# A change to a kernel

A Trainium2 kernel in raw Bass. Each change is traced through the code before it is run; then its result is given, and at the end why.

## The inputs

From the reference program:

~~~python
D_MODEL = 1024
BATCH = 1
SEQ = 256
DEPTH = 1
DEC_BATCH = 8
DEC_SEQ = 1
PAST_LEN = 2048
PAGE_SIZE = 128
POOL_WIDTH = D_MODEL // 2
POOL_GROUPS = 4
POOL_GROUP_DIM = POOL_WIDTH // POOL_GROUPS
POOL_WINDOWS = (2, 4, 8, 16)
POOL_HIST = max(POOL_WINDOWS) - 1
MLSTM_WIDTH = D_MODEL - POOL_WIDTH
MLSTM_HEADS = 4
HEAD_DIM = MLSTM_WIDTH // MLSTM_HEADS
CHUNK = 128
MIX_WIDTH = POOL_WIDTH + MLSTM_WIDTH
IN_COLS = POOL_WIDTH + 4 * MLSTM_WIDTH + 2 * MLSTM_HEADS
N_EXPERTS = 32
TOP_K = 4
D_FF = D_MODEL
SWIGLU_ALPHA = 1.702
SWIGLU_LIMIT = 7.0
MOE_BLOCK = 128
PLE_DIM = 256
DN_ALPHA = (2 * DEPTH) ** 0.25
DN_BETA = (8 * DEPTH) ** -0.25
LN_EPS = 1e-5
F32 = jnp.float32
kernel_name = 'hybrid_pool_mlstm_moe_deepnorm_step'
_drawn_inputs = setup_inputs
def setup_inputs(seed: int = 0) -> dict:
    key = jax.random.key(seed)
    ks = jax.random.split(key, 27)
    def nrm(k, shape, s):
        return s * jax.random.normal(k, shape, F32)
    H, dh = MLSTM_HEADS, HEAD_DIM
    return {
        'x_prompt': nrm(ks[0], (BATCH, SEQ, D_MODEL), 1.0),
        'x_sample': nrm(ks[1], (DEC_BATCH, DEC_SEQ, D_MODEL), 1.0),
        'state_pool': nrm(ks[2], (DEPTH, DEC_BATCH, POOL_HIST, POOL_WIDTH), 1.0),
        'state_mlstm_C': nrm(ks[3], (DEPTH, DEC_BATCH, H, dh, dh), 0.1),
        'state_mlstm_n': nrm(ks[4], (DEPTH, DEC_BATCH, H, dh), 0.1),
        'state_mlstm_m': nrm(ks[5], (DEPTH, DEC_BATCH, H), 0.5),
        'p_prompt': nrm(ks[6], (DEPTH, BATCH, SEQ, PLE_DIM), 1.0),
        'p_sample': nrm(ks[7], (DEPTH, DEC_BATCH, DEC_SEQ, PLE_DIM), 1.0),
        'w_in': nrm(ks[8], (DEPTH, D_MODEL, IN_COLS), D_MODEL ** -0.5),
        'b_i': nrm(ks[9], (DEPTH, H), 0.1),
        'b_f': jax.random.uniform(ks[10], (DEPTH, H), F32, 3.0, 6.0),
        'w_pool': nrm(ks[11], (DEPTH, POOL_GROUPS, POOL_GROUP_DIM, POOL_GROUP_DIM), POOL_GROUP_DIM ** -0.5),
        'pool_scale': 1.0 + nrm(ks[12], (DEPTH, POOL_WIDTH), 0.1),
        'mh_g': 1.0 + nrm(ks[13], (DEPTH, MLSTM_WIDTH), 0.1),
        'w_out': nrm(ks[14], (DEPTH, MIX_WIDTH, D_MODEL), DN_BETA * MIX_WIDTH ** -0.5),
        'ln1_g': 1.0 + nrm(ks[15], (DEPTH, D_MODEL), 0.1),
        'ln1_b': nrm(ks[16], (DEPTH, D_MODEL), 0.02),
        'w_router': nrm(ks[17], (DEPTH, D_MODEL, N_EXPERTS), D_MODEL ** -0.5),
        'b_router': nrm(ks[18], (DEPTH, N_EXPERTS), 0.01),
        'w_mlp1': nrm(ks[19], (DEPTH, N_EXPERTS, D_MODEL, 2 * D_FF), D_MODEL ** -0.5),
        'b_mlp1': nrm(ks[20], (DEPTH, N_EXPERTS, 2 * D_FF), 0.02),
        'w_mlp2': nrm(ks[21], (DEPTH, N_EXPERTS, D_FF, D_MODEL), DN_BETA * D_FF ** -0.5),
        'b_mlp2': nrm(ks[22], (DEPTH, N_EXPERTS, D_MODEL), 0.02),
        'ln2_g': 1.0 + nrm(ks[23], (DEPTH, D_MODEL), 0.1),
        'ln2_b': nrm(ks[24], (DEPTH, D_MODEL), 0.02),
        'w_ple': nrm(ks[25], (DEPTH, PLE_DIM, D_MODEL), DN_BETA * PLE_DIM ** -0.5),
        'w_ple_gate': nrm(ks[26], (DEPTH, D_MODEL, D_MODEL), D_MODEL ** -0.5),
    }
def setup_inputs(seed=0):
    import zlib
    import numpy as np
    out = dict(_drawn_inputs(seed))
    spreads = {}
    factors = {'b_router': 3.347, 'b_mlp1': 8.0, 'b_mlp2': 6.29, 'ln2_b': 2.974}
    for name, (base, spread) in spreads.items():
        noise = np.random.default_rng([zlib.crc32(name.encode()), seed]).standard_normal(out[name].shape)
        drawn = base * np.exp(spread * noise) if base else spread * noise
        out[name] = __import__('jax').numpy.asarray(drawn.astype(out[name].dtype))
    for name, factor in factors.items():
        out[name] = (out[name] * factor).astype(out[name].dtype)
    return out
~~~

## The kernel

This version passes the check below. Parts that the changes do not touch are left out, as marked.

~~~python
from contextlib import ExitStack
import numpy as np
import concourse.bass as bass
from concourse import mybir
F32 = mybir.dt.float32
BF16 = mybir.dt.bfloat16
I32 = mybir.dt.int32
U32 = mybir.dt.uint32
ALU = mybir.AluOpType
ACT = mybir.ActivationFunctionType
AX = mybir.AxisListType
P = 128
D = 1024
KD = D // P
SEQ = 256
SAMPLES = 8
TOK = SEQ + SAMPLES
CHUNKS = [(0, P), (P, P), (SEQ, SAMPLES)]
# ... lines 19 to 22 left out
STATES = SAMPLES * HEADS
EXPERTS = 32
TOPK = 4
FF = 1024
PLE = 256
BLOCK = 64
PASSES = -(-TOK // BLOCK)
STEP = 4
BUFFERS = STEP
TABLE = PASSES * EXPERTS + 2 * STEP
# ... lines 33 to 37 left out
SLOTS = 16
SLOT = 2048
UNITS = 12
FIRST = 4
# ... lines 42 to 48 stand in the diff
C_HIST = C_EXP + EXPERTS
C_CNT = C_HIST + 4 * SAMPLES
C_RANK = C_CNT + 4 * 16
C_HALF = C_RANK + 3 * TOPK
C_LIM = C_HALF + 1
C_BLK = C_LIM + 4
C_EPS = C_BLK + PASSES
# ... lines 56 to 58 left out
C_END = C_KIND + 2
def constants():
# ... lines 61 to 64 left out
    t[:, C_BEFORE:C_BEFORE + P] = p[:, None] < p[None, :]
# ... lines 66 to 68 left out
    for g, w in enumerate(WINDOWS):
        for b in range(SAMPLES):
            t[b * HIST + HIST + 1 - w:(b + 1) * HIST, C_HIST + g * SAMPLES + b] = 1.0
        t[:, C_CNT + 16 * g:C_CNT + 16 * g + 16] = w / np.minimum(np.arange(16) + 1, w)
    for c, (t0, _) in enumerate(CHUNKS):
        for k in range(TOPK):
            t[:, C_RANK + TOPK * c + k] = TOPK * (t0 + p) + k - FAR
    t[:, C_HALF] = 2 * FAR + p // BLOCK
    t[:, C_LIM:C_LIM + 4] = BLOCK * np.arange(1, 5)
    t[:, C_BLK:C_BLK + PASSES] = FAR - BLOCK * np.arange(PASSES)
# ... lines 79 to 84 left out
def build(nc, consts, x_prompt, x_sample, state_pool, state_C, state_n, state_m, p_prompt, p_sample,
# ... lines 86 to 89 left out
    with ExitStack() as ctx:
        def sb(name, shape, dt=F32):
            return ctx.enter_context(nc.sbuf_tensor(name, shape, dt))
        sems = {}
        def sem(name):
            if name not in sems:
                sems[name] = ctx.enter_context(nc.semaphore(name))
            return sems[name]
        ctx.enter_context(nc.allow_non_contiguous_dma(reason="gate columns and small states"))
        ring = sb("ring", [P, SLOTS, SLOT])
        cst = sb("cst", [P, C_END])
        xreg = sb("xreg", [P, 3 * D])
        lnreg = sb("lnreg", [P, 2 * D])
        proj = sb("proj", [P, TILES, TOK])
        xT = sb("xT", [P, KD, TOK])
        mixT = sb("mixT", [P, KD, TOK])
        wgate = sb("wgate", [P, KD, 2 * HEADS])
        wpool = sb("wpool", [P, 4, P])
        hist_mix = sb("hist_mix", [P, D])
        hist = hist_mix[:, 0:4 * P]
        bias_parts = sb("bias_parts", [3 * EXPERTS, 3 * FF], BF16)
        window = sb("window", [P, 2, 16 + SEQ])
        small = sb("small", [P, 160])
        srow = sb("srow", [STATES, 7, HD])
        scol = sb("scol", [P, 4, STATES])
        stat = sb("stat", [P, 64])
        bank = [ctx.enter_context(nc.psum_tensor(f"bank{b}", [P, 512], F32)) for b in range(8)]
        ident = cst[:, C_ID:C_ID + P]
        ones = cst[:, C_ONES:C_ONES + P]
        eps = cst[:, C_EPS:C_EPS + 1]
        xtok = xreg[:, :].rearrange("p (c d) -> p c d", c=3)
        ktok = xreg[:, 0:1024].rearrange("p (c h d) -> p c h d", c=2, h=HEADS)
# ... lines 122 to 134 left out
        gates = sb("gates", [2 * HEADS, TOK])
# ... lines 136 to 149 left out
        brout = sb("brout", [1, EXPERTS])
# ... lines 151 to 163 left out
        scq = sb("scq", [P, STATES])[:, :]
        s_spread = small[0:2 * HEADS, 54:86]
        ukeep = sb("ukeep", [P, 4, HIST + SAMPLES])
        urow = sb("urow", [HIST + SAMPLES, 4 * P])
        SMALL_OUTS = 4
        Cfin = window[:, :, :].rearrange("p a t -> p (a t)")[:, 0:512].rearrange("p (h d) -> p h d", h=HEADS)
        mix2 = hist_mix[0:SAMPLES, :]
# ... lines 171 to 184 left out
        logits = part(EXPERTS)
        top = part(8)
        gate4 = part(3 * TOPK).rearrange("p (c k) -> p c k", c=3)
# ... lines 188 to 193 stand in the diff
        pos_table = part(3 * TABLE).rearrange("p (c n) -> p c n", c=3)
        val_table = part(6 * TABLE).rearrange("p (c n v) -> p c n v", c=3, v=2)
        mask = part(3 * EXPERTS).rearrange("p (c e) -> p c e", c=3)
        assert off[0] <= T_O * TOK
# ... lines 198 to 203 left out
        assert off[0] <= TILES * TOK
# ... lines 205 to 208 left out
        sel = sb("sel", [3 * EXPERTS, 2, BLOCK], BF16)
        egate = sb("egate", [P, BUFFERS])
        erow = sb("erow", [P, BUFFERS], U32)
        idx8 = sb("idx8", [P, 8], U32)
        extra = sb("extra", [P, 1], I32)
        wrout = sb("wrout", [P, KD, EXPERTS])
        x1T = xT
        q_row = nc.dram_tensor("q_row", (STATES, HD), F32).ap()
        k_row = nc.dram_tensor("k_row", (STATES, HD), F32).ap()
        ff_rows = nc.dram_tensor("ff_rows", (TOK * TOPK * 2, 512), F32).ap()
# ... lines 219 to 233 left out
        def ff_sum(c):
            return slots(10 + 2 * c, 2, 4096).rearrange("p (k d) -> p k d", k=TOPK)
# ... lines 236 to 240 left out
        before = [2 if s < 4 else 1 if s < 10 else 0 for s in range(SLOTS)]
        @block.sync
        def _(sp):
# ... lines 244 to 246 left out
            def load_block(b):
                col = COLUMNS_IN[b]
                for half in range(2):
                    s = 2 * b + half
                    sp.dma_start(ring[:, s, :].rearrange("p (k n) -> p k n", k=4),
                                 w_in[0, 512 * half:512 * half + 512, col:col + 512]
                                 .rearrange("(k p) n -> p k n", p=P)).then_inc(sem(f"slot{s}"), 16)
# ... lines 254 to 263 left out
            def load_w_out(s):
                sp.wait_ge(sem("tile_ps"), 4 * (s // 2) + 4)
                sp.dma_start(ring[:, s, :].rearrange("p (k n) -> p k n", k=2),
                             w_out[0, 256 * s:256 * s + 256, :].rearrange("(k p) n -> p k n", p=P))\
                  .then_inc(sem(f"slot{s}"), 16)
# ... lines 269 to 281 left out
            def load_unit(e, j, u):
                s = slot_of(UNITS * j + u)
                sp.dma_start(unit_place(s, u), unit_weights(e, u)).then_inc(sem(f"slot{s}"), 16)
            for n in range(UNITS * STEP):
                s = slot_of(n)
                if n < UNITS:
                    if s < 10:
                        sp.wait_ge(sem("tile_ps"), 4 * (s // 2) + 4)
                    if s == 8:
# ... lines 291 to 293 left out
                        sp.dma_start(xtok[0:SAMPLES, 2, :], x_sample[:, 0, :]).then_inc(sem("x_again"), 16)
                    if s == 10:
                        sp.wait_ge(sem("hT_ps"), 2)
                        sp.dma_start(lnreg[:, 0:D], ln1_g.partition_broadcast(P).rearrange("p o d -> p (o d)"))\
                          .then_inc(sem("ln1_in"), 16)
                        sp.wait_ge(sem("cfin_ps"), 2)
                        sp.dma_start(lnreg[:, D:2 * D], ln1_b.partition_broadcast(P).rearrange("p o d -> p (o d)"))\
                          .then_inc(sem("ln1_in"), 16)
# ... lines 302 to 305 left out
                elif n < SLOTS:
                    sp.wait_ge(sem("mix_ps"), 5)
                else:
                    sp.wait_ge(sem("units_used"), n - SLOTS + 1)
                load_unit(n // UNITS, n // UNITS, n % UNITS)
            def load_body(e, done):
                for n in range(UNITS * STEP):
                    sp.wait_ge(sem("units_used"), done + (n - SLOTS + 1))
                    load_unit(e + n // UNITS, n // UNITS, n % UNITS)
            bodies = EXPERTS // STEP
            with sp.Fori(1, bodies) as i:
                load_body(i * STEP, i * (STEP * UNITS))
            sp.wait_ge(sem("passes_ready"), 1)
            npass = sp.value_load(extra[0:1, 0:1], min_val=0, max_val=PASSES - 1) + 1
            with sp.If(npass > 1):
                with sp.Fori(1, npass) as b:
                    with sp.Fori(0, bodies) as i:
                        load_body(i * STEP, b * (EXPERTS * UNITS) + i * (STEP * UNITS))
            sp.nop()
            used = npass * (EXPERTS * UNITS)
# ... lines 326 to 355 stand in the diff
                for half in range(2):
                    sp.wait_ge(sem("y_done"), 2 * i + half + 1)
# ... lines 358 to 363 left out
        def _(pe):
            pe.wait_ge(sem("cst_in"), 16)
            for g in range(6):
                c, half = g // 2, g % 2
                n = CHUNKS[c][1]
# ... lines 369 to 377 left out
            for k in range(KD):
                last = pe.matmul(bank[6][0:2 * HEADS, 0:TOK], wgate[:, k, :], xT[:, k, :],
                                 start=(k == 0), stop=(k == KD - 1))
            last.then_inc(sem("gates_ps"), 1)
            pe.wait_ge(sem("hist_in"), 16)
            for g in range(4):
                last = pe.matmul(bank[7][:, g * SAMPLES:(g + 1) * SAMPLES], hist[0:SAMPLES * HIST, g * P:(g + 1) * P],
# ... lines 385 to 387 left out
            def project(t):
# ... lines 389 to 392 left out
                for k in range(KD):
                    s = 2 * b + k // 4
                    if j == 0 and k % 4 == 0:
                        pe.wait_ge(sem(f"slot{s}"), 16)
# ... lines 397 to 446 left out
            pe.matmul(bank[7][:, 28:32], ones[0:HEADS, :], ddiag, start=True, stop=True).then_inc(sem("gcol_ps"), 1)
# ... lines 448 to 478 left out
            pe.matmul(bank[6][:, 0:STATES], ones[0:STATES, :], sdiag, start=True, stop=True).then_inc(sem("sbc_ps"), 1)
# ... lines 480 to 511 left out
            memory(1, bank[4], bank[3][:, 16:20]).then_inc(sem("mem_ps"), 1)
            project(19)
            pe.wait_ge(sem("pool_done"), 4)
            for g in range(4):
                last = pe.transpose(bank[7][0:HIST + SAMPLES, g * P:(g + 1) * P], ukeep[:, g, :], ident)
            last.then_inc(sem("cfin_ps"), 1)
            def mix(c, banks, ks, halves=range(2)):
                t0, n = CHUNKS[c]
                for half in halves:
                    for k in ks:
                        w = ring[:, k // 2, :].rearrange("p (k n) -> p k n", k=2)
                        last = pe.matmul(banks[half][0:n, :], mixT[:, k, t0:t0 + n],
                                         w[:, k % 2, half * 512:half * 512 + 512], start=(k == 0), stop=(k == KD - 1))
                    if ks[-1] == KD - 1:
                        last.then_inc(sem("mix_ps"), 1)
            def router(i):
                c = ORDER[i]
                t0, n = CHUNKS[c]
                for half in range(2):
# ... lines 531 to 535 left out
                        kk = 4 * half + k
                        last = pe.transpose(bank[6 + half][:, k * P:k * P + n],
                                            xtok[0:n, c, kk * P:(kk + 1) * P], ident[0:n, 0:n])
                    last.then_inc(sem("x1T_ps"), 1)
                if i == 0:
                    pe.wait_ge(sem("wrout_in"), 32)
                else:
                    pe.wait_ge(sem("logits_done"), i)
                pe.wait_ge(sem("x1T_done"), 2 * i + 2)
                pe.matmul(bank[4][0:n, 0:EXPERTS], ones[0:1, 0:n], brout[:, :], start=True, stop=False)
                for k in range(KD):
                    last = pe.matmul(bank[4][0:n, 0:EXPERTS], x1T[:, k, t0:t0 + n], wrout[:, k, :],
                                     start=False, stop=(k == KD - 1))
                last.then_inc(sem("logits_ps"), 1)
            for s in range(4):
                pe.wait_ge(sem(f"slot{s}"), 32)
            pe.wait_ge(sem("tile_act"), 12)
            first, second = (bank[0], bank[1]), (bank[2], bank[5])
            mix(0, first, range(4))
# ... lines 555 to 557 left out
            mix(1, second, range(4))
# ... lines 559 to 562 left out
            mix(0, first, range(4, KD))
# ... lines 564 to 573 left out
            for k in range(KD):
                w = ring[:, k // 2, :].rearrange("p (k n) -> p k n", k=2)
                for q in range(4):
                    last = pe.matmul(bank[3][32 * q:32 * q + SAMPLES, 0:256], mixT[:, k, SEQ:TOK],
                                     w[:, k % 2, 256 * q:256 * q + 256], start=(k == 0), stop=(k == KD - 1))
            last.then_inc(sem("mix_ps"), 1)
            pe.wait_ge(sem("hT_done"), 2)
            mix(1, second, range(4, KD), range(0, 1))
            router(0)
# ... lines 583 to 599 stand in the diff
                for c, (_, n) in enumerate(CHUNKS):
                    for h in range(2):
# ... lines 602 to 608 left out
            def expert(n, j):
# ... lines 610 to 617 left out
                for k in range(KD):
                    u = UNITS * j + k
                    s = slot_of(u)
                    pe.wait_ge(sem(f"slot{s}"), i4 * 12 + 16 * (before[s] + landings(u)))
                    for q in range(2):
                        for t in range(2):
                            col = FF * t + 512 * q
                            last = pe.matmul(bank[q][BLOCK * t:BLOCK * (t + 1), :], xgT[:, k % 4, k // 4, :],
                                             ring[:, s, col:col + 512], start=False, stop=(k == KD - 1))
# ... lines 627 to 640 left out
                for k in range(8):
                    u = UNITS * j + 8 + k // 2
                    s = slot_of(u)
                    if k % 2 == 0:
                        pe.wait_ge(sem(f"slot{s}"), i4 * 12 + 16 * (before[s] + landings(u)))
# ... lines 646 to 657 left out
            npass = pe.value_load(extra[0:1, 0:1], min_val=0, max_val=PASSES - 1) + 1
            with pe.Fori(0, npass * EXPERTS, STEP) as n:
                for j in range(STEP):
                    expert(n + j, j)
            pe.wait_ge(sem("out_done"), npass * EXPERTS + 1)
            pe.wait_ge(sem("xg_done"), npass * (3 * EXPERTS) + 3)
            pe.wait_ge(sem("ple_in"), 64)
            for c, (t0, n) in enumerate(CHUNKS):
# ... lines 666 to 668 left out
                last.then_inc(sem("pT_ps"), 1)
            pT = ring[:, 9, 768:768 + 2 * TOK].rearrange("p (k n) -> p k n", k=2)
# ... lines 671 to 676 stand in the diff
                t0, n = CHUNKS[c]
                for half in range(2):
                    g = 2 * i + half
                    if g >= 2:
                        pe.wait_ge(sem("ple_done"), g - 1)
                    for k in range(2):
                        last = pe.matmul(bank[4 + half][0:n, :], pT[:, k, t0:t0 + n],
                                         wple_sb[:, k, half * 512:half * 512 + 512], start=(k == 0), stop=(k == 1))
                    last.then_inc(sem("ple_ps"), 1)
            def turn_x2(i):
                c = LAST_ORDER[i]
                n = CHUNKS[c][1]
                for half in range(2):
                    g = 2 * i + half
                    pe.wait_ge(sem("ln2_ready"), g + 1)
                    if g >= 2:
                        pe.wait_ge(sem("x2T_done"), g - 1)
                    for k in range(4):
                        kk = 4 * half + k
                        last = pe.transpose(bank[6 + half][:, k * P:k * P + n],
                                            xtok[0:n, c, kk * P:(kk + 1) * P], ident[0:n, 0:n])
                    last.then_inc(sem("x2T_ps"), 1)
            def gates_half(i, half):
                c = LAST_ORDER[i]
# ... lines 701 to 706 stand in the diff
                last.then_inc(sem("gate_ps"), 1)
# ... lines 708 to 728 stand in the diff
        def _(dve):
            counts = {}
            def step(ins, name="dve_chain"):
                counts[name] = counts.get(name, 0) + 1
                ins.then_inc(sem(name), 1)
                dve.wait_ge(sem(name), counts[name])
            TT = dve.tensor_tensor
            TS = dve.tensor_scalar
            STT = dve.scalar_tensor_tensor
            def over(col, shape):
                return col.to_broadcast(shape)
            for g in (0, 2, 4):
                c = g // 2
                t0, n = CHUNKS[c]
                dve.wait_ge(sem("xT_ps"), g + 1)
                dve.tensor_copy(xT[:, 0:4, t0:t0 + n], bank[g][:, :].rearrange("p (k t) -> p k t", k=4)[:, :, 0:n])\
# ... lines 745 to 855 left out
            dve.engine_nop().then_inc(sem("vtok_done"), 1)
# ... lines 857 to 900 left out
            step(TT(den, bank[3][:, 12:16], sc1, ALU.mult))
            step(TT(den, den, bank[3][:, 8:12], ALU.add), "num_done")
            head(1, hout[:, 1], den)
            mix_heads(0)
            step(TT(CT, CT, dec_b.unsqueeze(2).to_broadcast([P, HEADS, P]), ALU.mult))
            step(TT(CT, CT, bank[4][:, :].rearrange("p (h d) -> p h d", h=HEADS), ALU.add))
            step(TT(nstate, nstate, dec_b, ALU.mult))
            step(TT(nstate, nstate, bank[3][:, 16:20], ALU.add), "ct_ready")
            dve.wait_ge(sem("scq_ps"), 1)
            step(TS(srow[:, SCQ, :], bank[7][0:STATES, 0:P], s_col[S_SC], None, ALU.mult))
            step(STT(srow[:, SY, :], srow[:, SV, :], s_col[S_QK], srow[:, SCQ, :], ALU.mult, ALU.add))
            step(STT(s_col[S_T], s_col[S_DEN], -1.0, s_col[S_DEN], ALU.mult, ALU.max))
            step(TT(s_col[S_T], s_col[S_T], s_col[S_EMT], ALU.max))
# ... lines 914 to 927 left out
            def layer_norm(i, c, n, name):
                x = xtok[0:n, c, :]
                halves = [slice(0, 512), slice(512, 1024)]
                dve.wait_ge(sem("dve_chain"), counts["dve_chain"])
                step(dve.bn_aggr(ln_mv[0:n, :], ln_bn[0:n, :]), name + "_mv")
                for s in halves:
                    more(STT(x[:, s], x[:, s], ln_mv[0:n, 0:1], lnreg[0:n, s], ALU.subtract, ALU.mult))
                dve.wait_ge(sem(name + "_rstd"), i + 1)
                step(dve.reciprocal(ln_rstd[0:n, :], ln_rstd[0:n, :]))
                for h, s in enumerate(halves):
                    more(STT(x[:, s], x[:, s], ln_rstd[0:n, :], lnreg[0:n, D + 512 * h:D + 512 * h + 512],
                             ALU.mult, ALU.add), name + "_ready")
            def half_stats(n, half, x):
                more(dve.bn_stats(ln_bn[0:n, 6 * half:6 * half + 6], x))
            def route(i):
                c = ORDER[i]
                t0, n = CHUNKS[c]
                dve.wait_ge(sem("logits_ps"), i + 1)
                step(dve.tensor_copy(logits[0:n, :], bank[4][0:n, 0:EXPERTS]), "logits_done")
                step(dve.max(top[0:n, :], logits[0:n, :]))
                more(TS(gsum[0:n, 0:1], top[0:n, 0:1], -1.0, None, ALU.mult), "top_ready")
                step(dve.max_index(idx8[0:n, :], top[0:n, :], logits[0:n, :]))
                step(dve.tensor_copy(idx4[0:n, :], idx8[0:n, 0:TOPK]))
                step(TT(oh4[0:n, c], cst[0:n, C_EXP:C_EXP + EXPERTS].unsqueeze(1).to_broadcast([n, TOPK, EXPERTS]),
                        idx4[0:n, :].unsqueeze(2).to_broadcast([n, TOPK, EXPERTS]), ALU.is_equal))
                step(dve.tensor_reduce(mask[0:n, c, :], oh4[0:n, c].rearrange("p k e -> p e k"), AX.X, ALU.add),
                     "mask_ready")
                dve.wait_ge(sem("top_exp"), i + 1)
                step(dve.tensor_reduce(gsum[0:n, 1:2], gate4[0:n, c, :], AX.X, ALU.add))
                step(dve.reciprocal(gsum[0:n, 2:3], gsum[0:n, 1:2]))
                step(TS(gate4[0:n, c, :], gate4[0:n, c, :], gsum[0:n, 2:3], None, ALU.mult), "gate4_ready")
            dve.wait_ge(sem("ln1_in"), 32)
            dve.wait_ge(sem("x_again"), 48)
            for i, c in enumerate(ORDER):
                n = CHUNKS[c][1]
                if c == 2:
                    dve.wait_ge(sem("mix2_done"), 4)
                    x = xtok[0:n, c, :]
                    step(STT(x, x, ALPHA, mix2, ALU.mult, ALU.add))
                    for half in range(2):
                        half_stats(n, half, x[:, 512 * half:512 * half + 512])
                else:
                    for half in range(2):
# ... lines 971 to 973 left out
                        step(STT(x, x, ALPHA, b[0:n, :], ALU.mult, ALU.add))
                        half_stats(n, half, x)
                layer_norm(i, c, n, "ln1")
                if i == 0:
                    step(dve.memset(mask, 0.0))
                else:
# ... lines 980 to 985 stand in the diff
                more(TT(pos_table[:, c, 0:PASSES * EXPERTS].rearrange("p (b e) -> p b e", b=PASSES),
                        posm[:, c, :].unsqueeze(1).to_broadcast([P, PASSES, EXPERTS]),
                        cst[:, C_BLK:C_BLK + PASSES].unsqueeze(2).to_broadcast([P, PASSES, EXPERTS]), ALU.add))
            def one_hot(n, parity):
                TT(onehot, cst[:, C_SLOT:C_SLOT + P].unsqueeze(1).to_broadcast([P, 3, P]),
                   pos_table[:, :, bass.ds(n, 1)].to_broadcast([P, 3, P]), ALU.is_equal).then_inc(sem("onehot_ready"), 1)
                dve.tensor_copy(info, val_table[:, :, bass.ds(n, 1), :].rearrange("p c o v -> p c (o v)"))\
                   .then_inc(sem("onehot_ready"), 1)
                dve.tensor_copy(sel[:, parity, :], cst[0:3 * EXPERTS, bass.ds(n + C_SEL, 1)]
                                .to_broadcast([3 * EXPERTS, BLOCK])).then_inc(sem("onehot_ready"), 1)
            def gathered(n, buffer):
                dve.wait_ge(sem("gathered"), n + 1)
                TS(erow[:, buffer:buffer + 1], bank[5][:, 0:1], 2.0, cst[:, C_HALF:C_HALF + 1], ALU.mult, ALU.add)\
                    .then_inc(sem("xg_done"), 1)
                dve.tensor_copy(egate[:, buffer:buffer + 1], bank[5][:, 1:2]).then_inc(sem("xg_done"), 1)
            def turned(n):
                dve.wait_ge(sem("xgT_ps"), n + 1)
                dve.tensor_copy(xgT, bank[6][:, :].rearrange("p (q h s) -> p q h s", q=4, h=2)).then_inc(sem("xg_done"), 1)
            def expert(n, j):
# ... lines 1005 to 1007 left out
                dve.wait_ge(sem("units_used"), n * UNITS + 8)
# ... lines 1009 to 1015 left out
                STT(lin, lin, 1.0, glu, ALU.add, ALU.mult).then_inc(sem("h_read"), 1)
                dve.wait_ge(sem("h_read"), n + 2)
                dve.wait_ge(sem("sig_ready"), n + 1)
                TT(act_out.rearrange("p (q f) -> p q f", q=2), lin, sig, ALU.mult).then_inc(sem("act_ready"), 1)
                dve.wait_ge(sem("rows_left"), n + 2)
                gathered(n + 1, (j + 1) % BUFFERS)
                turned(n + 1)
            dve.wait_ge(sem("dve_chain"), counts["dve_chain"])
# ... lines 1024 to 1030 stand in the diff
            gathered(0, 0)
            turned(0)
            dve.wait_ge(sem("passes_ready"), 1)
            npass = dve.value_load(extra[0:1, 0:1], min_val=0, max_val=PASSES - 1) + 1
            with dve.Fori(0, npass * EXPERTS, STEP) as n:
                for j in range(STEP):
                    expert(n + j, j)
            pT = ring[:, 9, 768:768 + 2 * TOK].rearrange("p (k n) -> p k n", k=2)
            for c, (t0, n) in enumerate(CHUNKS):
                dve.wait_ge(sem("pT_ps"), c + 1)
                dve.tensor_copy(pT[:, :, t0:t0 + n], bank[c][:, 0:2 * P].rearrange("p (k t) -> p k t", k=2)[:, :, 0:n])\
                   .then_inc(sem("pT_done"), 1)
            dve.wait_ge(sem("ln2_in"), 32)
            for i, c in enumerate(LAST_ORDER):
                n = CHUNKS[c][1]
                f = ff_sum(c)[0:n]
                dve.wait_ge(sem(f"ff_in0{c}"), 16)
                step(STT(xtok[0:n, c, :], xtok[0:n, c, :], ALPHA, f[:, 0, :], ALU.mult, ALU.add))
                step(TT(xtok[0:n, c, :], xtok[0:n, c, :], f[:, 1, :], ALU.add))
                dve.wait_ge(sem(f"ff_in1{c}"), 16)
                step(TT(xtok[0:n, c, :], xtok[0:n, c, :], f[:, 2, :], ALU.add))
                for half in range(2):
                    x = xtok[0:n, c, 512 * half:512 * half + 512]
                    step(TT(x, x, f[:, 3, 512 * half:512 * half + 512], ALU.add))
                    half_stats(n, half, x)
                layer_norm(i, c, n, "ln2")
            for i, c in enumerate(LAST_ORDER):
                n = CHUNKS[c][1]
# ... lines 1059 to 1065 stand in the diff
                    step(TT(xtok[0:n, c, s], xtok[0:n, c, s], gate, ALU.add), "y_done")
        @block.scalar
        def _(act):
            act.dma_start(cst[:, :], consts).then_inc(sem("cst_in"), 16)
# ... lines 1070 to 1073 left out
            act.dma_start(hist[0:SAMPLES * HIST, :], state_pool[0].rearrange("b r d -> (b r) d"))\
               .then_inc(sem("hist_in"), 16)
            for g in (1, 3, 5):
                c = g // 2
                t0, n = CHUNKS[c]
                act.wait_ge(sem("xT_ps"), g + 1)
                act.copy(xT[:, 4:8, t0:t0 + n], bank[g][:, :].rearrange("p (k t) -> p k t", k=4)[:, :, 0:n])\
# ... lines 1081 to 1089 left out
            act.dma_start(wrout[:, :, :], w_router[0].rearrange("(k p) e -> p k e", p=P)).then_inc(sem("wrout_in"), 16)
            act.dma_start(brout[:, :], b_router).then_inc(sem("wrout_in"), 16)
# ... lines 1092 to 1127 left out
            act.activation(s_col[S_T], s_col[S_T], ACT.Ln, bias=ones[0:STATES, 0:1]).then_inc(sem("soft_done"), 1)
# ... lines 1129 to 1163 left out
            act.copy(urow[:, :], bank[7][0:HIST + SAMPLES, :]).then_inc(sem("cfin_done"), 1)
# ... lines 1165 to 1172 left out
            def ln_root(i, c, name):
                n = CHUNKS[c][1]
                act.wait_ge(sem(name + "_mv"), i + 1)
                if i:
                    act.wait_ge(sem(name + "_ready"), 2 * i)
                root(ln_rstd[0:n, :], ln_mv[0:n, 1:2], name + "_rstd")
            def turned(i, c, name):
                t0, n = CHUNKS[c]
                for half in range(2):
                    act.wait_ge(sem(name + "_ps"), 2 * i + half + 1)
                    act.copy(x1T[:, 4 * half:4 * half + 4, t0:t0 + n],
                             bank[6 + half][:, :].rearrange("p (k t) -> p k t", k=4)[:, :, 0:n])\
                       .then_inc(sem(name + "_done"), 1)
            def top_exp(i):
                n = CHUNKS[ORDER[i]][1]
                act.wait_ge(sem("top_ready"), i + 1)
                act.activation(gate4[0:n, ORDER[i], :], top[0:n, 0:TOPK], ACT.Exp, bias=gsum[0:n, 0:1]).then_inc(sem("top_exp"), 1)
            ln_root(0, 0, "ln1")
            act.wait_ge(sem("mix_ps"), 3)
            for q in range(4):
                act.copy(mix2[:, 256 * q:256 * q + 256], bank[3][32 * q:32 * q + SAMPLES, 0:256])\
                   .then_inc(sem("mix2_done"), 1)
            turned(0, ORDER[0], "x1T")
            ln_root(1, 2, "ln1")
            top_exp(0)
            turned(1, ORDER[1], "x1T")
            ln_root(2, 1, "ln1")
            top_exp(1)
            turned(2, ORDER[2], "x1T")
            top_exp(2)
            def expert(n, j):
                act.wait_ge(sem("glu_ready"), n * 2 + 2)
                act.activation(sig, glu, ACT.Sigmoid, scale=SIG).then_inc(sem("sig_ready"), 1)
                act.wait_ge(sem("gathered"), n + 2)
# ... lines 1207 to 1209 left out
                act.wait_ge(sem("units_used"), n * UNITS + UNITS)
# ... lines 1211 to 1217 left out
            npass = act.value_load(extra[0:1, 0:1], min_val=0, max_val=PASSES - 1) + 1
            with act.Fori(0, npass * EXPERTS, STEP) as n:
                for j in range(STEP):
                    expert(n + j, j)
            def embedded(i):
                c = LAST_ORDER[i]
                n = CHUNKS[c][1]
                for half in range(2):
                    act.wait_ge(sem("ple_ps"), 2 * i + half + 1)
# ... lines 1227 to 1251 stand in the diff
        def _(pool):
            chain = [0]
            def step(ins):
                chain[0] += 1
                ins.then_inc(sem("pool_chain"), 1)
                pool.wait_ge(sem("pool_chain"), chain[0])
            step(pool.memset(window[:, :, 0:16], 0.0))
            for g, w in enumerate(WINDOWS):
# ... lines 1260 to 1264 left out
                while shift < w:
                    step(pool.tensor_tensor(window[:, 1 - src, 16:], window[:, src, 16:],
                                            window[:, src, 16 - shift:16 + SEQ - shift], ALU.add))
                    src, shift = 1 - src, 2 * shift
                first = window[:, src, 16:32]
                step(pool.tensor_tensor(first, first, cst[:, C_CNT + 16 * g:C_CNT + 16 * g + 16], ALU.mult))
                if g == 0:
                    pool.wait_ge(sem("hist_done"), 1)
                hs = histsum[:, g * SAMPLES:(g + 1) * SAMPLES]
                step(pool.tensor_tensor(hs, hs, u[:, SEQ:TOK], ALU.add))
# ... lines 1275 to 1277 left out
                step(pool.tensor_copy(ukeep[:, g, HIST:HIST + SAMPLES], u[:, SEQ:TOK]))
                step(pool.tensor_tensor(u[:, SEQ:TOK], hs, u[:, SEQ:TOK], ALU.subtract))
                step(pool.tensor_tensor(u[:, 0:SEQ], window[:, src, 16:], u[:, 0:SEQ], ALU.subtract))
                pool.engine_nop().then_inc(sem("z_ready"), 1)
            pool.wait_ge(sem("cq_in"), 32)
            step(pool.tensor_tensor(qb, qb, Cst, ALU.mult))
            pool.engine_nop().then_inc(sem("scq_parts"), 1)
            pool.wait_ge(sem("sbc_done"), 1)
            step(pool.tensor_tensor(Cst, Cst, scol[:, 0, :].unsqueeze(2).to_broadcast([P, STATES, HD]), ALU.mult))
            pool.wait_ge(sem("sbc_done"), 2)
            pool.wait_ge(sem("kb_in"), 16)
            step(pool.tensor_tensor(kb, kb, scol[:, 1, :].unsqueeze(2).to_broadcast([P, STATES, HD]), ALU.mult))
            step(pool.tensor_tensor(Cst, Cst, kb, ALU.add))
            pool.engine_nop().then_inc(sem("Cnew_done"), 1)
            pool.dma_start(C_sample[0].rearrange("b h v k -> v (b h) k"), Cst).then_inc(sem("C_out"), 16)
            pool.wait_ge(sem("cfin_done"), 3)
            pool.dma_start(pool_sample[0, :, HIST - 1, :], urow[HIST:HIST + SAMPLES, :]).then_inc(sem("small_out"), 16)
# ... lines 1295 to 1298 left out
            pool.dma_start(n_sample[0].rearrange("b h k -> (b h) k"), srow[:, SN, :]).then_inc(sem("rows_out0"), 16)
            pool.dma_start(m_sample.rearrange("o b h -> (b h) o"), s_col[S_M]).then_inc(sem("rows_out1"), 16)
# ... lines 1301 to 1310 stand in the diff
                                            ALU.mult))
                    step(pool.tensor_tensor(oh4v[0:n, 0:2], oh4v[0:n, 0:2], oh4v[0:n, 2:4], ALU.add))
                    step(pool.tensor_tensor(vrow[0:n, v, :], oh4v[0:n, 0], oh4v[0:n, 1], ALU.add))
                    step(pool.tensor_copy(table[:, v], vrow[0:n, v, :].unsqueeze(1).to_broadcast([n, PASSES, EXPERTS])))
            pool.engine_nop().then_inc(sem("values_ready"), 1)
            pool.wait_ge(sem("ln1_ready"), 6)
            pool.dma_start(lnreg[:, 0:D], ln2_g.partition_broadcast(P).rearrange("p o d -> p (o d)"))\
                .then_inc(sem("ln2_in"), 16)
            pool.dma_start(lnreg[:, D:2 * D], ln2_b.partition_broadcast(P).rearrange("p o d -> p (o d)"))\
                .then_inc(sem("ln2_in"), 16)
# ... lines 1321 to 1330 left out
            for _ in range(2):
                pool.engine_nop().then_inc(sem("rows_left"), 1)
            pool.wait_ge(sem("passes_ready"), 1)
            last_row = pool.alloc_register("last_row")
            pool.reg_mov(last_row, TOK * TOPK * 2 - 1)
            npass = pool.value_load(extra[0:1, 0:1], min_val=0, max_val=PASSES - 1) + 1
            with pool.Fori(0, npass * EXPERTS, STEP) as n:
# ... lines 1338 to 1357 left out
~~~

## The check

Each version is built for the chip and then run in the instruction-level simulator with its race detector on. The run must end, and the outputs must be finite and agree with the reference within bounds. A version can fail by a data race, a semaphore race, a deadlock, NaN or inf, wrong values, a read of memory that it has not written, or a refusal by the build. The simulator fills memory that was never written with NaN and refuses most reads of bytes that still belong to an earlier tile.

## Change 1, to the kernel above

~~~diff
--- before.py
+++ after.py
@@ -42,7 +42,7 @@
 COLUMNS_IN = (0, 512, 1024, 1536, 2048)
 T_U, T_Q, T_K, T_V, T_O = range(0, 20, 4)
 TILES = 20
-LAST_ORDER = (2, 0, 1)
+LAST_ORDER = (0, 2, 1)
 ORDER = (0, 2, 1)
 C_ID, C_CAUSAL, C_BEFORE, C_ONES, C_SLOT = 0, 128, 256, 384, 512
 C_EXP = 640
@@ -188,6 +188,7 @@
         idx4 = part(4)
         gsum = part(4)
         oh4v = sb("oh4v", [P, TOPK, EXPERTS])
+        oh4_last = sb("oh4_last", [P, TOPK, EXPERTS])[:, :, :]
         oh4 = part(3 * TOPK * EXPERTS).rearrange("p (c k e) -> p c k e", c=3, k=TOPK)
         vrow = part(2 * EXPERTS).rearrange("p (v e) -> p v e", v=2)
         posm = part(3 * EXPERTS).rearrange("p (c e) -> p c e", c=3)
@@ -326,30 +327,28 @@
             def wait_slot(s):
                 sp.wait_ge(sem("units_used"), used + ((s - FIRST) % SLOTS + 1 - SLOTS))
             def load_gate_weights(i):
-                wait_slot(4 + i)
                 sp.dma_start(ring[:, 4 + i, :].rearrange("p (k n) -> p k n", k=2),
                              w_ple_gate[0, 256 * i:256 * i + 256, :].rearrange("(k p) n -> p k n", p=P))\
-                  .then_inc(sem("wpg_in"), 16)
-            for i in range(2):
-                load_gate_weights(i)
+                  .then_inc(sem(f"slot{4 + i}"), 16)
             wait_slot(9)
             sp.dma_start(ring[:, 8, :].rearrange("p (k n) -> p k n", k=2),
                          w_ple[0].rearrange("(k p) n -> p k n", p=P)).then_inc(sem("ple_in"), 16)
             for c, (t0, n) in enumerate(CHUNKS):
                 src = p_prompt[0, 0, t0:t0 + n, :] if c < 2 else p_sample[0, :, 0, :]
                 sp.dma_start(ring[0:n, 9, c * PLE:(c + 1) * PLE], src).then_inc(sem("ple_in"), 16)
+            load_gate_weights(0)
             sent = npass * (16 * EXPERTS // STEP) + 16
             for j in range(BUFFERS):
                 sp.wait_ge(sem(f"rows_out{j}"), sent)
             for c in LAST_ORDER:
                 t0, n = CHUNKS[c]
-                if c == 1:
-                    load_gate_weights(2)
-                    load_gate_weights(3)
                 for part_ in range(2):
                     sp.dma_start(ff_sum(c)[0:n, 2 * part_:2 * part_ + 2, :].rearrange("p k d -> p (k d)"),
                                  ff_rows.rearrange("(t r) f -> t (r f)", r=2 * TOPK)
                                  [t0:t0 + n, 2048 * part_:2048 * part_ + 2048]).then_inc(sem(f"ff_in{part_}{c}"), 16)
+                if c == 2:
+                    for i in range(1, 4):
+                        load_gate_weights(i)
             for i, c in enumerate(LAST_ORDER):
                 t0, n = CHUNKS[c]
                 dst = y_prompt[0, t0:t0 + n, :] if c < 2 else y_sample[:, 0, :]
@@ -583,17 +582,21 @@
             mix(1, second, range(4, KD), range(1, 2))
             router(1)
             router(2)
+            def count_places(chunks):
+                for a in chunks:
+                    m = CHUNKS[a][1]
+                    for c in range(a, 3):
+                        left = cst[0:m, C_BEFORE:C_BEFORE + P] if a == c else ones[0:m, :]
+                        pe.matmul(bank[3][:, c * EXPERTS:(c + 1) * EXPERTS], left, mask[0:m, a, :],
+                                  start=(a == 0 and c == 0), stop=False)
+                    last = pe.matmul(bank[3][:, 3 * EXPERTS:4 * EXPERTS], ones[0:m, :], mask[0:m, a, :],
+                                     start=False, stop=(a == 1))
+                return last
+            pe.wait_ge(sem("mask_ready"), 2)
+            pe.wait_ge(sem("mix2_done"), 4)
+            count_places((0, 2))
             pe.wait_ge(sem("mask_ready"), 3)
-            for c, (_, n) in enumerate(CHUNKS):
-                for a in range(c + 1):
-                    m = CHUNKS[a][1]
-                    left = cst[0:m, C_BEFORE:C_BEFORE + P] if a == c else ones[0:m, :]
-                    pe.matmul(bank[3][:, c * EXPERTS:(c + 1) * EXPERTS], left, mask[0:m, a, :],
-                              start=(a == 0), stop=(a == c))
-            for a in range(3):
-                m = CHUNKS[a][1]
-                last = pe.matmul(bank[4][:, 0:EXPERTS], ones[0:m, :], mask[0:m, a, :], start=(a == 0), stop=(a == 2))
-            last.then_inc(sem("pos_ps"), 1)
+            count_places((1,)).then_inc(sem("pos_ps"), 1)
             def gather():
                 for c, (_, n) in enumerate(CHUNKS):
                     pe.matmul(bank[5][:, 0:2], onehot[0:n, c, :], info[0:n, c, :], start=(c == 0), stop=(c == 2))
@@ -671,6 +674,8 @@
             wple_sb = ring[:, 8, :].rearrange("p (k n) -> p k n", k=2)
             def gate_weights(k):
                 return ring[:, 4 + k // 2, :].rearrange("p (k n) -> p k n", k=2)[:, k % 2, :]
+            weights_in = npass * (16 * EXPERTS * UNITS // SLOTS) + 16 * (before[4] + 1)
+            assert all(before[4 + i] == before[4] for i in range(4))
             gate_banks = {0: (bank[0], bank[1]), 1: (bank[2], bank[3])}
             def embedding(i):
                 c = LAST_ORDER[i]
@@ -701,6 +706,8 @@
                 t0, n = CHUNKS[c]
                 pe.wait_ge(sem("x2T_done"), 2 * i + 2)
                 for k in range(KD):
+                    if i == 0 and half == 0 and k % 2 == 0:
+                        pe.wait_ge(sem(f"slot{4 + k // 2}"), weights_in)
                     last = pe.matmul(gate_banks[c][half][0:n, :], x1T[:, k, t0:t0 + n],
                                      gate_weights(k)[:, half * 512:half * 512 + 512],
                                      start=(k == 0), stop=(k == KD - 1))
@@ -708,21 +715,18 @@
             pe.wait_ge(sem("pT_done"), 3)
             embedding(0)
             embedding(1)
+            embedding(2)
             turn_x2(0)
-            pe.wait_ge(sem("x2T_done"), 2)
-            pe.wait_ge(sem("ple_done"), 3)
-            pe.wait_ge(sem("wpg_in"), 64)
+            gates_half(0, 0)
+            turn_x2(1)
+            gates_half(0, 1)
+            pe.wait_ge(sem("ple_done"), 6)
             for k in range(KD):
                 for q in range(4):
                     last = pe.matmul(bank[4][32 * q:32 * q + SAMPLES, 0:256], x1T[:, k, SEQ:TOK],
                                      gate_weights(k)[:, 256 * q:256 * q + 256], start=(k == 0), stop=(k == KD - 1))
             last.then_inc(sem("gate_ps"), 2)
-            turn_x2(1)
-            gates_half(1, 0)
             turn_x2(2)
-            gates_half(1, 1)
-            pe.wait_ge(sem("sig_done"), 4)
-            embedding(2)
             gates_half(2, 0)
             gates_half(2, 1)
         @block.vector
@@ -980,6 +984,13 @@
                     route(i - 1)
             step(dve.memset(pos_table, FAR))
             route(2)
+            c = ORDER[2]
+            step(TT(oh4_last, oh4[:, c], cst[:, C_RANK + TOPK * c:C_RANK + TOPK * c + TOPK].unsqueeze(2)
+                    .to_broadcast([P, TOPK, EXPERTS]), ALU.mult))
+            step(dve.tensor_reduce(logits, oh4_last.rearrange("p k e -> p e k"), AX.X, ALU.add))
+            dve.wait_ge(sem("table_clear"), 1)
+            step(dve.tensor_copy(val_table[:, c, 0:PASSES * EXPERTS, 0].rearrange("p (b e) -> p b e", b=PASSES),
+                                 logits.unsqueeze(1).to_broadcast([P, PASSES, EXPERTS])))
             dve.wait_ge(sem("pos_ps"), 1)
             step(STT(posm, mask, -FAR, bank[3][:, 0:3 * EXPERTS].rearrange("p (c e) -> p c e", c=3), ALU.mult, ALU.add))
             for c in range(3):
@@ -1024,7 +1035,7 @@
             dve.engine_nop().then_inc(sem("h_read"), 1)
             dve.wait_ge(sem("values_ready"), 1)
             one_hot(0, 0)
-            step(dve.tensor_reduce(gsum[:, 0:1], bank[4][:, 0:EXPERTS], AX.X, ALU.max))
+            step(dve.tensor_reduce(gsum[:, 0:1], bank[3][:, 3 * EXPERTS:4 * EXPERTS], AX.X, ALU.max))
             step(TS(idx4, cst[:, C_LIM:C_LIM + 4], gsum[:, 0:1], None, ALU.is_lt))
             step(dve.tensor_reduce(gsum[:, 1:2], idx4, AX.X, ALU.add))
             step(dve.tensor_copy(extra[:, :], gsum[:, 1:2]), "passes_ready")
@@ -1059,7 +1070,7 @@
                 for half in range(2):
                     s = slice(512 * half, 512 * half + 512)
                     gate = ff_sum(c)[0:n, 0, s]
-                    dve.wait_ge(sem("sig_done"), 4 if c == 2 else 2 * i + half + 3)
+                    dve.wait_ge(sem("sig_done"), (half + 1, 6, half + 7)[i])
                     dve.wait_ge(sem("ple_done"), 2 * i + 2)
                     dve.wait_ge(sem("x2T_ps"), 2 * i + 2)
                     step(TT(gate, gate, ring[0:n, c, s], ALU.mult))
@@ -1227,25 +1238,22 @@
                     act.copy(ring[0:n, c, 512 * half:512 * half + 512], bank[4 + half][0:n, :])\
                        .then_inc(sem("ple_done"), 1)
             embedded(0)
-            ln_root(0, 2, "ln2")
             embedded(1)
-            turned(0, 2, "x2T")
-            ln_root(1, 0, "ln2")
-            turned(1, 0, "x2T")
-            ln_root(2, 1, "ln2")
-            turned(2, 1, "x2T")
-            act.wait_ge(sem("gate_ps"), 2)
-            for q in range(4):
-                act.activation(ff_sum(2)[0:SAMPLES, 0, 256 * q:256 * q + 256], bank[4][32 * q:32 * q + SAMPLES, 0:256],
-                               ACT.Sigmoid).then_inc(sem("sig_done"), 1)
+            embedded(2)
+            for i, c in enumerate(LAST_ORDER):
+                ln_root(i, c, "ln2")
+                turned(i, c, "x2T")
             def opened(i, half):
                 c = LAST_ORDER[i]
                 act.wait_ge(sem("gate_ps"), 2 * i + half + 1)
                 act.activation(ff_sum(c)[:, 0, 512 * half:512 * half + 512], bank[2 * c + half][:, :], ACT.Sigmoid)\
                    .then_inc(sem("sig_done"), 1)
-            opened(1, 0)
-            opened(1, 1)
-            embedded(2)
+            opened(0, 0)
+            opened(0, 1)
+            act.wait_ge(sem("gate_ps"), 4)
+            for q in range(4):
+                act.activation(ff_sum(2)[0:SAMPLES, 0, 256 * q:256 * q + 256], bank[4][32 * q:32 * q + SAMPLES, 0:256],
+                               ACT.Sigmoid).then_inc(sem("sig_done"), 1)
             opened(2, 0)
             opened(2, 1)
         @block.gpsimd
@@ -1301,10 +1309,11 @@
             pool.dma_start(pool_sample[0, :, 0:HIST - 1, :], state_pool[0, :, 1:HIST, :]).then_inc(sem("rows_out2"), 16)
             pool.dma_start(pool_prompt[0, 0], urow[0:HIST, :]).then_inc(sem("rows_out3"), 16)
             step(pool.memset(val_table, 0.0))
+            pool.engine_nop().then_inc(sem("table_clear"), 1)
             for i, c in enumerate(ORDER):
                 n = CHUNKS[c][1]
                 table = val_table[0:n, c, 0:PASSES * EXPERTS, :].rearrange("p (b e) v -> p v b e", b=PASSES)
-                for v in range(2):
+                for v in range(1 if i == 2 else 0, 2):
                     pool.wait_ge(sem("gate4_ready" if v else "mask_ready"), i + 1)
                     factor = gate4[0:n, c, :] if v else cst[0:n, C_RANK + TOPK * c:C_RANK + TOPK * c + TOPK]
                     step(pool.tensor_tensor(oh4v[0:n], oh4[0:n, c], factor.unsqueeze(2).to_broadcast([n, TOPK, EXPERTS]),
~~~

### Trace

1. The hunks, in order.
- `LAST_ORDER` becomes (0, 2, 1).
- `oh4_last`, a new [P, 4, 32] fp32 tile of 512 B per partition.
- SP: gate weights go to ring slots 4..7 without `wait_slot`, counted on `slot4`..`slot7` in place of `wpg_in`. Load 0 comes after the PLE loads, and 1..3 after the chunk 2 `ff_sum` load.
- PE: `count_places` keeps all counts in bank 3, with the totals in columns 96..127 instead of bank 4.
- PE: `weights_in`, and waits on it in `gates_half(0, 0)`.
- PE tail: all embeddings first, then turn 0, gates (0,0), turn 1, gates (0,1), the sample gate, turn 2, gates (2,·).
- DVE: rank values of chunk 1 go into `val_table`, behind `table_clear`. The totals are read from bank 3, and the `sig_done` thresholds change.
- ACT tail: reordered to match.
- Pool: `table_clear` added; at i = 2 only v = 1 runs.

2. Do the slot 4..7 loads overwrite live units? `wait_slot(9)` waits for `units_used` ≥ used + (5 + 1 − 16) = used − 10. Slot 4 needs used − 15 and slot 7 needs used − 12. All four loads follow that wait on SP, so it covers them. ACT and pool do not touch slots 4..7 in the printed lines.

3. Is `weights_in` the right count? One pass has 32 · 12 = 384 units over 16 slots, which is 24 loads or 384 increments per slot. `before[4]` to `before[7]` are all 1. With the gate load, npass = 1 gives 384 + 16 + 16 = 416, which matches 384 + 16 · 2. The last unit in the slot had landed before PE consumed it, and SP waited for that consumption, so only the full new increment can reach 416. `k % 2 == 0` waits on slots 4, 5, 6 and 7 at k = 0, 2, 4 and 6. Later users of the weights are behind these in PE order.

4. `ff_sum` loads: c = 0 takes slots 10-11, c = 2 slots 14-15, c = 1 slots 12-13. All are behind the four `rows_out` waits, and the places are disjoint from 4..9.

5. Counts in bank 3. The sample mix left its result there, and ACT reads it under `mix2_done`. PE waits for 4 of those before `count_places((0, 2))`. Is the accumulation sound? Only a = 0, c = 0 has `start=True`. The Trainium skill's PSUM page says that this clears the written-bits of the whole bank over the quadrants written. The output covers 128 partitions, so columns 32..127 have clear bits and the next matmuls overwrite. Then a = 2 adds to c = 2 and the total, and a = 1 adds to c = 1, c = 2 and the total. The sums equal the old ones. Mask chunks 0 and 2 are the first two of `ORDER`, so `mask_ready` ≥ 2 covers them, and ≥ 3 covers chunk 1.

6. Who might overwrite the totals before DVE reads them? DVE reads them before `passes_ready` and before `gathered(0, 0)`. Expert 0 needs the rows that `gathered(0, 0)` describes. PE loads `extra` before its expert loop as well. The second-layer banks of the expert are left out, but either use comes after the read through that dependence.

7. New DVE values. `oh4[:, 1]` was written in `route(2)` for n = 128; `logits` is free after that route, its last reader being DVE's own chained `max_index`. The write to `val_table` waits on `table_clear`, an `engine_nop` after the pool memset whose `step` has waited for its completion. Pool writes v = 1 and DVE v = 0, which are separate words. `info` is copied by DVE itself, after its own chained write and after `values_ready`. The removed pool pass for v = 0 of chunk 1 is replaced in full. The memset needs no later DVE event in the printed lines, so no cycle appears.

8. Embeddings. PE group g = 4 waits for `ple_done` ≥ 3 and g = 5 for ≥ 4. ACT runs `embedded(0..2)` first, giving 6. Banks 4 and 5 alternate correctly. The sample gate's bank 4 is free after `ple_done` ≥ 6.

9. Transposed activations, run by hand. `turn_x2(0)` (c = 0) posts `x2T_ps` 1, 2; ACT copies and posts `x2T_done` 1, 2. `gates_half(0, 0)` waits for `x2T_done` ≥ 2·0 + 2 = 2. `turn_x2(1)` is the sample chunk: g = 2 waits for `ln2_ready` ≥ 3 and `x2T_done` ≥ 1; g = 3 waits for 4 and 2. It posts `x2T_ps` 3, 4. `gates_half(0, 1)` again waits only for 2. Then PE waits for `ple_done` ≥ 6 and reads `x1T[:, k, SEQ:TOK]` for k = 0..7.

10. Who writes those columns? ACT's `turned(1, 2, "x2T")`: after `x2T_ps` ≥ 3 and ≥ 4 it does `act.copy(x1T[:, 4*half:4*half+4, 256:264], ...)` and posts `x2T_done` 3 and 4. Does PE wait for 4 anywhere before the sample matmuls? The largest value it has waited for is 2. The removed block had `pe.wait_ge(sem("x2T_done"), 2)`, enough when the samples were index 0; at index 1 the threshold should correspond to 4.

11. Could another wait imply it? `ple_done` 6 is posted by ACT in `embedded(2)`, ahead of every `turned`. `ln2_ready` ≥ 4 comes from DVE before the transposes. The `slot` waits concern DMAs. The first wait that reaches 3 is in `turn_x2(2)`, g = 4, after the sample gate. Nothing orders ACT's write with PE's read. One gate half of matmuls lies between, which is elapsed time only and no ordering; a late copy would leave the layer-1 sample values in `x1T`.

12. Remaining places. `gate_ps` runs 1, 2, then +2 = 4, then 5, 6; ACT waits for 1, 2, 4, 5, 6. `sig_done` is 1, 2, then 6 after four quarters, then 7, 8; DVE waits for (1, 2), 6, (7, 8). These agree. `gates_half(2, ·)` waits for `x2T_done` ≥ 6. No deadlock shows.

13. The rest of the chain closes, while the sample gate reads `x1T` columns 256..263 unordered with ACT's two copies. This missing order exists on every schedule, and a race detector should report it even when the timing is lucky. Wrong sample outputs are only a possible consequence. The forecast is a data race on `x1T` between PE and ACT.

Verdict before the run: it fails with a data race (chance of passing: 3 in 100).

### Result

The version failed with a data race.

~~~text
RaceCondition: Single-core race (core 0)
WRITE(xT) without proper synchronization with prior op READ(xT) which is PE instruction #2760, but this WRITE is only synchronized with PE instructions through #2747.
Prior Instruction I-2120 :  PE Matmult wait:S[ple_done]>=6 out=[dt.float32@bank4_set:[[512, 8], [1, 256]]] in=[dt.float32@ring_set+8192:[[32768, 128], [1, 256]], dt.float32@xT_set+256:[[2112, 128], [1, 8]]] start_tensor_calc=True stop_tensor_calc=False tile_size=(128, 32) tile_position=(0, 0) 
Current Instruction I-3201 : ACT TensorCopy wait:S[x2T_ps]>=3 out=[dt.float32@xT_set+256:[[2112, 128], [264, 4], [1, 8]]] in=[dt.float32@bank6_set:[[512, 128], [128, 4], [1, 8]]]  update:S[x2T_done]++1
~~~

## Trying a fix

Steps 10 and 11 found it: I-2120 is the first sample-gate matmul, held only by `ple_done` >= 6, and I-3201 is `turned(1, 2, "x2T")` writing its columns at `xT_set+256`. PE needs `x2T_done` >= 4 there; the other gate halves already use `2 * i + 2`.

~~~diff
--- before.py
+++ after.py
@@ -721,4 +721,5 @@
             turn_x2(1)
             gates_half(0, 1)
+            pe.wait_ge(sem("x2T_done"), 4)
             pe.wait_ge(sem("ple_done"), 6)
             for k in range(KD):
~~~

Both sample copies on ACT now precede the sample matmuls. The new wait cannot close a cycle: ACT needs `x2T_ps` 3 and 4 for them, which `turn_x2(1)` posts earlier on PE, and `ln2_ready` >= 2 from DVE before that. The later waits, `gate_ps` 4 and `sig_done` 6, keep their counts. What remains is a second fault in the tail that the stopped run had not reached, or in left-out lines. Chance of passing: 93 in 100.

The patched version passed the check.

The run confirms that waiting for `x2T_done` 4 cures the race and that the tail ends with accepted values; no chip run was made. For k = 0..3 a wait for 3 would be enough; the one wait for 4 covers both copies. `ple_done` >= 6 is the wait that I-2120 itself carries; the earlier waits that PE had passed, `x2T_done` 2 and `ln2_ready` 4 among them, do not cover the copies either. `count_places` and `weights_in` were not tested alone.

## Why change 1 failed

A consumer must be ordered after the writes of its own chunk, here by a wait for the count that ACT posts after them or for a later event. The rule follows from the code: ACT posts `x2T_done` twice per index, in the order of `LAST_ORDER`. Before the change the samples were index 0, so the removed `pe.wait_ge(sem("x2T_done"), 2)` protected these lines.

A chip could be harmed: the Trainium skill's architecture overview says engines synchronise only through semaphores, so PE could multiply stale activations.

The trace in hindsight. The forecast was right. Steps 9 to 11 decided it and hold: PE has waited only for `x2T_done` 2 when it reads columns 256..263, while ACT posts 3 and 4 for them. Step 6 rested partly on the expert's left-out bank lines. The failing run stopped before the outputs were compared, so it said nothing of the values of the bank 3 totals or the gate weights. The patched version carries both hunks, and its outputs agreed with the reference on these inputs, though neither hunk was tested alone.

To carry over. When the processing order of chunks is permuted, recompute each hand-written wait threshold from the counts posted for the chunk it reads (2 · index + 2 for `x2T_done` here), above all in a special-case block that does not use the indexed helper.
